# A change to a kernel

A Trainium2 kernel in raw Bass. Each change is traced through the code before it is run; then its result is given, and at the end why.

## The inputs

From the reference program:

~~~python
D_MODEL = 1024
BATCH = 1
SEQ = 256
DEPTH = 1
D_MIX = D_MODEL
ATTN_WIDTH = D_MIX // 2
CONV_WIDTH = D_MIX - ATTN_WIDTH
N_HEADS = 8
HEAD_DIM = ATTN_WIDTH // N_HEADS
CONV_KERNEL = 31
MOBA_BLOCK = 256
MOBA_TOPK = 3
Q_CHUNK = 64
ROPE_THETA = 10000.0
D_FF = -(-8 * D_MODEL // (3 * 256)) * 256
EPS = 1e-6
D_IN = 3 * ATTN_WIDTH + 2 * CONV_WIDTH
DEPTH_2 = 2
CHUNK = 64
HEAD_DIM_2 = 64
D_FF_2 = 2816
Q_BLOCK = 128
DSA_Q_BLOCK = 32
A_HEADS = D_MODEL // (4 * HEAD_DIM_2)
A_VDIM = 2 * HEAD_DIM_2
B_HEADS = D_MODEL // (2 * HEAD_DIM_2)
IDX_HEADS = 8
IDX_DIM = 32
TOPK_MAX = 256
C_HEADS = D_MODEL // HEAD_DIM_2
C_LEFT_CHUNKS = 8
MAX_REL = 256
REL_TABLE = MAX_REL + CHUNK
MIX_WIDTH = A_HEADS * A_VDIM + B_HEADS * HEAD_DIM_2
EVEN_SIZES = (2 * A_HEADS * HEAD_DIM_2, 2 * A_HEADS * HEAD_DIM_2, A_HEADS * A_VDIM,
              B_HEADS * HEAD_DIM_2, B_HEADS * HEAD_DIM_2, B_HEADS * HEAD_DIM_2,
              IDX_HEADS * IDX_DIM, IDX_DIM, IDX_HEADS)
def setup_inputs(seed=0):
    out = dict(first_inputs(seed))
    for name, value in second_inputs(seed + 1).items():
        if name != "x":
            out[name + "_2"] = value
    return out
def setup_inputs(seed=0):
    import zlib
    import numpy as np
    out = dict(_drawn_inputs(seed))
    spreads = {}
    factors = {'q_norm_g': 7.378,
     'k_norm_g': 6.8,
     'even_subln_2': 64.0,
     'odd_rel_bias_2': 4.661,
     'glu_b': 2.872,
     'conv_ln_g': 3.061,
     'norm2_g': 3.788,
     'norm_g_2': 3.266}
    for name, (base, spread) in spreads.items():
        noise = np.random.default_rng([zlib.crc32(name.encode()), seed]).standard_normal(out[name].shape)
        drawn = base * np.exp(spread * noise) if base else spread * noise
        out[name] = __import__('jax').numpy.asarray(drawn.astype(out[name].dtype))
    for name, factor in factors.items():
        out[name] = (out[name] * factor).astype(out[name].dtype)
    return out
~~~

## The kernel

This version passes the check below. Parts that the changes do not touch are left out, as marked.

~~~python
import math
from contextlib import ExitStack
import numpy as np
import concourse.bass as bass
from concourse import mybir
F32 = mybir.dt.float32
F32R = mybir.dt.float32r
ALU = mybir.AluOpType
ACT = mybir.ActivationFunctionType
AX = mybir.AxisListType
P = 128
S = 256
# ... lines 13 to 46 left out
def build(nc, a, out, phases):
    stack = ExitStack()
    with stack:
        def sb(name, shape, dt=F32):
            return stack.enter_context(nc.sbuf_tensor(name, shape, dt))
        def sem(name):
            return stack.enter_context(nc.semaphore(name))
# ... lines 54 to 69 left out
        mean_w = sb("mean_w", [P, P])
# ... lines 71 to 75 left out
        bank = [psum[:, i, :] for i in range(8)]
# ... lines 77 to 138 left out
                V["L"] = attention_plan(
                    16, lambda h: heads64((aq, bq)[h // 8], h % 8), lambda h: heads64((ak, bk)[h // 8], h % 8),
                    lambda h, kt: (av[:, kt, 128 * (h // 2):128 * (h // 2) + 128] if h < 8
                                   else bv[:, kt, 64 * h - 512:64 * h - 512 + wide4(h)]),
                    lambda h, t: (bank[6 + h % 2][:, 256 * t + 128 * (h // 2 % 2):256 * t + 128 * (h // 2 % 2) + 128] if h < 8
                                  else bank[4 + h // 4][:, 256 * t + 64 * (h % 4):256 * t + 64 * (h % 4) + wide4(h)]),
                    lambda h, t: (table_mask(masks[:, 384:512], masks[:, 256:512]) if h < 8
                                  else table_mask(sel[:, 0:128], sel[:, 128:384]))(h, t), h0)
                V["L"].update(qz=(wv(2304, S), wv(9872, S)), q2=lambda h: (aq, bq)[h // 8][:, h % 8 // 2, :],
                              k2=lambda h: (ak, bk)[h // 8][:, h % 8 // 2, :], z0=0)
                h0 += 16
                w = a["even_w_in_2"][0]
                at = 3 * HW
                turned = lambda c0, dst, i: (w, c0 + UC * i, UC, ("rope", 64, dst[:, 2 * i:2 * i + 2, :], None))
                val = lambda c0, dst, i: (w, c0 + UC * i, UC, ("v", dst[:, :, UC * i:UC * (i + 1)]))
                ph["units"] = [(w, 6 * HW, UC, ("rope", 32, iq, None)), (w, 6 * HW + UC, 40, ("tail", 32, ik, None)),
                               turned(0, aq, 0), turned(HW, ak, 0), val(2 * HW, av, 0), turned(0, aq, 1), turned(HW, ak, 1), val(2 * HW, av, 1),
                               turned(at, bq, 0), turned(at + HW, bk, 0), val(at + 2 * HW, bv, 0),
                               turned(at, bq, 1), turned(at + HW, bk, 1), val(at + 2 * HW, bv, 1)]
                ph["bank"] = [0, 1, 2, 3] + [j % 2 for j in range(10)]
                ph["w_out"] = a["even_w_out_2"][0]
            else:
                q, k, v = wv(2304, 8, S), wv(4352, 8, S), wv(6400, T, D)
                bias = wv(8448, 4, 256)
                V = dict(bias=bias, q=q, k=k, o=[wv(2304 + 512 * g, T, 256) for g in range(4)])
                def reversed_bias(h, t):
                    n = P * (t + 1)
                    b = bias[:, h % 4, 0:n]
                    return bass.AP(b.tensor, b.offset + n - 1, [list(b.ap[0]), [-1, n]])
                V["L"] = attention_plan(16, lambda h: heads64(q, h), lambda h: heads64(k, h),
                                        lambda h, kt: v[:, kt, 64 * h:64 * h + wide4(h)],
                                        lambda h, t: bank[6 + h // 4 % 2][:, 256 * t + 64 * (h % 4):256 * t + 64 * (h % 4) + wide4(h)],
                                        reversed_bias, h0, bias=True)
                V["L"].update(qz=(wv(9472, S), wv(9728, S)), q2=lambda h, q=q: q[:, h // 2, :], k2=lambda h, k=k: k[:, h // 2, :], z0=16)
                h0 += 16
                w = a["odd_w_in_2"][0]
                ph["units"] = ([(w, 2 * D + UC * i, UC, ("v", v[:, :, UC * i:UC * (i + 1)])) for i in range(4)]
                               + [(w, D * kind + UC * i, UC, ("c",)) for i in range(4) for kind in range(2)])
                ph["w_out"] = a["odd_w_out_2"][0]
            ph["views"] = V
        raw_in = [sem(f"raw_in{i}") for i in range(RAWS)]
        half_in = sem("half_in")
        half_hi = sem("half_hi")
        half_lo = sem("half_lo")
        line_in = sem("line_in")
        ones_set = sem("ones_set")
        g_spread = sem("g_spread")
        setup_in = [sem(f"setup_in{i}") for i in range(3)]
        x_in = [sem(f"x_in{t}") for t in range(T)]
        ident_in = sem("ident_in")
        summed0 = sem("summed0")
        yg_done = sem("yg_done")
        glu_ok = sem("glu_ok")
        tap_made = sem("tap_made")
        tap_added = sem("tap_added")
        spread_ok = sem("spread_ok")
        halves_out = sem("halves_out")
        diff_ok = sem("diff_ok")
        hi_done = sem("hi_done")
        lo_done = sem("lo_done")
        unit_used = sem("unit_used")
        consts_set = sem("consts_set")
        params_T = sem("params_T")
        params_ok = sem("params_ok")
        x_ready = sem("x_ready")
        sq_done = sem("sq_done")
        ms_ready = sem("ms_ready")
        rstd_ready = sem("rstd_ready")
        xn_ready = sem("xn_ready")
        x_T = sem("x_T")
        t_hi_ok = sem("t_hi_ok")
        t_lo_ok = sem("t_lo_ok")
        silu_done = sem("silu_done")
        prod_done = sem("prod_done")
        gate_part = sem("gate_part")
        gate_sum = sem("gate_sum")
        up_part = sem("up_part")
        up_sum = sem("up_sum")
        prodhi_done = sem("prodhi_done")
        prodlo_done = sem("prodlo_done")
# ... lines 219 to 224 stand in the diff
        f_T = sem("f_T")
        dve_step = sem("dve_step")
        bank_free = [sem(f"bank_free{i}") for i in range(4)]
        roped = sem("roped")
        rope_T = sem("rope_T")
        rope_kept = sem("rope_kept")
        conv_ok = sem("conv_ok")
        qsq_read = sem("qsq_read")
        diag_made = sem("diag_made")
        piece_done = sem("piece_done")
        side_ok = sem("side_ok")
        setup_done = sem("setup_done")
        mean_ok = sem("mean_ok")
        cen_ok = sem("cen_ok")
        sq4_ok = sem("sq4_ok")
        var_ok = sem("var_ok")
        z_ok = sem("z_ok")
        swish_ok = sem("swish_ok")
        qsq_ok = sem("qsq_ok")
        s_done = sem("s_done")
        nmax_ok = sem("nmax_ok")
        p_done = sem("p_done")
        pt_done = sem("pt_done")
        qz_ok = sem("qz_ok")
        ikz_ok = sem("ikz_ok")
        pt_kept = sem("pt_kept")
        o_done = sem("o_done")
        o_ready = sem("o_ready")
        o_T = sem("o_T")
        idx_done = sem("idx_done")
        idx_relu = sem("idx_relu")
        idx_added = sem("idx_added")
        bias_in = [sem(f"bias_in{i}") for i in range(4)]
        bias_set = sem("bias_set")
        lam_sum = sem("lam_sum")
        lam_exp = sem("lam_exp")
        out_done = sem("out_done")
        n_units = n_ffn = n_rope = n_rstd = n_lo = n_x = 0
        widths = {}
        uses = [0] * 4
        for ph in phases:
            ph["n0"] = n_units
            if ph["kind"] == "ffn":
                ph["f"] = n_ffn
                n_ffn += 1
                n_units += 3 * CHUNKS
            elif ph["kind"] == "mix":
                ph["r0"] = n_rope
                n_rope += sum(u[3][0] in ("rope", "tail") for u in ph["units"])
                ph["left"] = []
                for j, u in enumerate(ph["units"]):
                    widths[n_units + j] = u[2]
                    if ph["which"] == "odd" and j >= 4:
                        continue
                    b = ph.setdefault("bank", [j % 4 for j in range(12)])[j]
                    uses[b] += 1
                    ph["left"].append(uses[b])
                n_units += len(ph["units"]) + 4
            ph["after"] = n_units
            ph["lo0"] = n_lo
            if ph.get("take") in ("add", "post"):
                ph["x0"] = n_x
                n_x += 2 * T
            n_lo += {"edge": 2 * T * (ph.get("g") is not None), "ffn": 0, "mix": 4}[ph["kind"]]
            n_rstd += {"edge": T * (ph.get("take") == "post") + T * (ph.get("g") is not None), "ffn": 0,
                       "mix": {"first": 5, "even": 2}.get(ph.get("which"), 0)}[ph["kind"]]
            ph["rstd"] = n_rstd
        N_UNITS = n_units
        for ph, following in zip(phases, phases[1:]):
            ph["xb"] = (0, 2) if following["kind"] == "ffn" else (6, 4)
            if ph["kind"] == "edge":
                following["edge"] = ph
                ph["lend"] = following.get("which") == "even"
            else:
                ph["next"], following["early"] = following, ph["kind"] == "ffn"
        GLU_B, DW_B, LN_G, LN_B = 0, 8, 12, 16
        PARTS = CHUNKS + 1
        WIDE = CHUNKS - 3
        def col_src(w, c0, nc_=UC):
            return w.rearrange("(k p) n -> p k n", p=P)[:, :, bass.ds(c0, nc_)]
# ... lines 305 to 325 left out
        def _(sp):
# ... lines 327 to 332 left out
            for ph in phases:
                n = ph["n0"]
                if ph["kind"] == "mix":
                    for w, c0, width, _ in ph["units"]:
# ... lines 337 to 359 left out
        def _(act):
# ... lines 361 to 784 left out
        def _(pool):
# ... lines 786 to 789 left out
            nc.gpsimd.memset(minus_half[:, :], -0.5).then_inc(consts_set, 1)
            nc.gpsimd.memset(mean_w[:, :], 1.0 / HW).then_inc(consts_set, 1)
            pool.wait_ge(consts_set, 2)
# ... lines 793 to 915 left out
        def _(pe):
# ... lines 917 to 922 left out
                nc.tensor.matmul(o, lh, rl, start=False, stop=False)
                return nc.tensor.matmul(o, ll, rh, start=False, stop=stop)
            def w_cols(n, width=UC):
                v = [w[:, n % SLOTS, 0:KT * width].rearrange("p (k n) -> p k n", k=KT) for w in (w_hi, w_lo)]
                return v
            fresh = [0]
            def by_channels(n, b, turn=0):
                if n == 0:
                    pe.wait_ge(half_lo, 1)
                else:
                    pe.wait_ge(lo_done, n + 1 + turn * SLOTS)
                wh, wl = w_cols(n)
                for c in range(2):
                    for k in range(KT):
                        if n == 0 and c == 0 and k == KT // 2:
                            pe.wait_ge(lo_done, 1)
                        mm = three(bank[b][:, c * S:(c + 1) * S], wh[:, k, c * P:(c + 1) * P], wl[:, k, c * P:(c + 1) * P],
                                   t_hi[:, k, :], t_lo[:, k, :], k == 0, k == KT - 1)
                mm.then_inc(unit_used, 1)
            def tile_ready(t, k):
                if k % 4 == 0:
                    pe.wait_ge(t_lo_ok, fresh[0] + 2 * t + k // 4 + 1)
            def by_tokens_tile(n, b, t, width=UC, at=None):
                pe.wait_ge(lo_done, n + 1)
                wh, wl = w_cols(n, width)
                ts = slice(t * P, (t + 1) * P)
                at = t * UC if at is None else at
                for k in range(KT):
                    tile_ready(t, k)
                    mm = three(bank[b][:, at:at + width], t_hi[:, k, ts], t_lo[:, k, ts], wh[:, k, :], wl[:, k, :], k == 0, k == KT - 1)
                return mm
            def by_channels_wide(n, b, turn=0):
                pe.wait_ge(lo_done, n + 1 + turn * SLOTS)
                wh, wl = w_cols(n)
                for c in range(2):
                    o, cs = bank[b + c], slice(c * P, (c + 1) * P)
                    for k in range(KT):
                        mm = nc.tensor.matmul(o[:, :], wh[:, k, cs], t_both[:, k, :, :].rearrange("p a s -> p (a s)"),
                                              start=k == 0, stop=k == KT - 1)
                        if k == 0:
                            for j in range(KT):
                                nc.tensor.matmul(o[:, 0:S], wl[:, j, cs], t_hi[:, j, :], start=False, stop=False)
                mm.then_inc(unit_used, 1)
            def pair_cols(w, n, k):
                a, b = n % SLOTS, (n + 1) % SLOTS
                v = w[:, a, k * UC:(k + 1) * UC]
                return bass.AP(v.tensor, v.offset, [list(v.ap[0]), [(b - a) * UNIT, 2], [1, UC]])
            def by_tokens_pair(n, b, t, between=None):
                pe.wait_ge(lo_done, n + 2)
                ts = slice(t * P, (t + 1) * P)
                for k in range(KT):
                    tile_ready(t, k)
                    if between and k == KT // 2:
                        between()
                    mm = three(bank[b][:, :], t_hi[:, k, ts], t_lo[:, k, ts], pair_cols(w_hi, n, k), pair_cols(w_lo, n, k),
                               k == 0, k == KT - 1)
                return mm
            def by_halves(n, lh, ll, t):
                pe.wait_ge(lo_done, n + 1)
                wh, wl = [w[:, n % SLOTS, :].rearrange("p (r n) -> p r n", r=2) for w in (w_hi, w_lo)]
                for h in range(2):
                    for r in range(2):
                        mm = three(bank[2 * t + h][:, :], lh(r, t), ll(r, t), wh[:, r, h * 512:(h + 1) * 512],
                                   wl[:, r, h * 512:(h + 1) * 512], False, r == 1)
                    mm.then_inc(unit_used if h else last_half, 1)
            def by_rows(n, lh, ll, first=False, last=False, turn=0, tiles=range(T), rs=range(2)):
                pe.wait_ge(lo_done, n + 1 + turn * SLOTS)
                wh, wl = [w[:, n % SLOTS, :].rearrange("p (r n) -> p r n", r=2) for w in (w_hi, w_lo)]
                for r in rs:
                    for t in tiles:
                        for h in range(2):
                            mm = three(bank[2 * t + h][:, :], lh(r, t), ll(r, t), wh[:, r, h * 512:(h + 1) * 512],
                                       wl[:, r, h * 512:(h + 1) * 512], first and r == 0, last and r == 1)
                if 1 not in rs:
                    pass
                elif T - 1 in tiles:
                    mm.then_inc(unit_used, 1)
                elif last:
                    mm.then_inc(summed0, 1)
            def edge(ph):
# ... lines 1003 to 1012 stand in the diff
                    pe.wait_ge(setup_in[0], 16 * 2)
# ... lines 1014 to 1021 stand in the diff
                for k in range(KT):
                    if k % 4 == 0:
                        pe.wait_ge(xn_ready, nx(xn_ready))
                    mm = nc.tensor.transpose(bank[ph["xb"][t] + k // 4][:, (k % 4) * P:(k % 4 + 1) * P],
                                             xn[:, t, k * P:(k + 1) * P], ident[:, :])
                    if k % 4 == 3:
                        mm.then_inc(x_T, 1)
            def ffn(ph):
                n0, c0 = ph["n0"], PARTS * ph["f"]
                def down(n, c, part, turn=0, halves=False, **how):
                    pe.wait_ge(prodlo_done, c0 + part + 1 + turn * 2)
                    hi, lo = [lambda r, t, f=f: f[:, c % 2, r * S + t * P:r * S + (t + 1) * P] for f in (f_hi, f_lo)]
                    if halves:
                        by_halves(n, hi, lo, 1)
                    else:
                        by_rows(n, hi, lo, turn=turn, **how)
                def turn_f(part, b):
                    pe.wait_ge(prod_done, 1 + c0 + part + 1)
                    for t in range(T):
                        for c in range(2):
                            mm = nc.tensor.transpose(bank[4 + 2 * b][:, c * S + t * P:c * S + (t + 1) * P],
                                                     f_p[:, b, t * UC + c * P:t * UC + (c + 1) * P], ident[:, :])
                    mm.then_inc(f_T, 1)
                def turn_last(t):
                    pe.wait_ge(prod_done, 1 + c0 + CHUNKS + t)
                    for c in range(2):
                        mm = nc.tensor.transpose(bank[4 + t][:, c * P:(c + 1) * P], f_p[:, 0, t * UC + c * P:t * UC + (c + 1) * P], ident[:, :])
                    mm.then_inc(f_T, 1)
                def gate_up(c, i=0):
                    k = WIDE * ph["f"] + c - 2
                    if c > 2:
                        pe.wait_ge(gate_sum, k + i * 2)
                    by_channels_wide(n0 + 3 * c - 1, 4, i)
                    if c > 2:
                        pe.wait_ge(up_sum, k + i * 2)
                    else:
                        pe.wait_ge(prodlo_done, c0 + 2)
                    by_channels_wide(n0 + 3 * c, 6, i)
                by_tokens_pair(n0, 4, 0)
                by_tokens_tile(n0 + 2, 6, 0)
                turn_x(ph["edge"], 1)
                by_tokens_tile(n0 + 3, 6, 0, at=UC)
                by_tokens_pair(n0, 5, 1).then_inc(unit_used, 2)
                by_tokens_pair(n0 + 2, 7, 1, lambda: turn_f(0, 0)).then_inc(unit_used, 2)
                down(n0 + 4, 0, 0, first=True)
                turn_f(1, 1)
                gate_up(2)
                down(n0 + 7, 1, 1)
                with pe.Fori(0, CHUNKS // 2 - 2) as i:
                    for j in range(2):
                        gate_up(3 + j, i)
                        down(n0 + 10 + 3 * j, j, 2 + j, i)
                gate_up(CHUNKS - 2)
                down(n0 + 3 * (CHUNKS - 3) + 4, 0, CHUNKS - 3)
                last = CHUNKS - 1
                pe.wait_ge(gate_sum, WIDE * (ph["f"] + 1))
                for t in range(T):
                    by_tokens_pair(n0 + 3 * last - 1, 4 + t, t).then_inc(unit_used if t else half_used, 2 if t else 1)
                    down(n0 + 3 * last + 1, last - 1, last - 1, tiles=(t,), rs=(0,))
                    turn_last(t)
                    down(n0 + 3 * last + 1, last - 1, last - 1, tiles=(t,), rs=(1,))
                    if t:
                        turn_x(ph["next"], 0)
                    down(n0 + 3 * last + 2, last, last + t, last=True, tiles=(t,), halves=t and ph["next"]["g"] is None)
            def turn_rope(V, role, b):
                r = nx(roped) - 1
                pe.wait_ge(roped, r + 1)
                for p in range(1 if role[0] == "tail" else 2):
                    for t in range(T):
                        mm = nc.tensor.transpose(bank[b][:, p * S + t * P:p * S + (t + 1) * P],
                                                 V["qr"][:, r % 2, t, p * P:(p + 1) * P], ident[:, :])
                mm.then_inc(rope_T, 1)
            def first_four(ph, then={}):
                n0 = ph["n0"]
                for j in range(4):
                    if ph["left"][j] > 1:
                        pe.wait_ge(bank_free[j], ph["left"][j] - 1)
                for j in range(4):
                    if j == 2:
                        pe.wait_ge(x_ready, ph["edge"]["x0"] + 3)
# ... lines 1102 to 1316 left out
            def mix_first(ph):
# ... lines 1318 to 1388 left out
                for ct in range(4):
                    mm = nc.tensor.matmul(bank[4][:, 0:S], mean_w[:, :], V["acc"][:, ct, :], start=ct == 0, stop=ct == 3)
# ... lines 1391 to 1395 left out
                for t in range(T):
                    for ct in range(4):
                        mm = nc.tensor.matmul(bank[4][:, S + t:S + t + 1], V["sq"][:, ct, t * P:(t + 1) * P], mean_w[:, 0:1],
# ... lines 1399 to 1423 left out
        def _(dve):
# ... lines 1425 to 1587 left out
            def rope_parts(ph, j, tab):
                _, _, width, role = ph["units"][j]
# ... lines 1590 to 1788 left out
            def mix_even(ph):
# ... lines 1790 to 1796 left out
                def take(n):
                    for _ in range(n):
# ... lines 1799 to 1977 left out
~~~

## The check

Each version is built for the chip and then run in the instruction-level simulator with its race detector on. The run must end, and the outputs must be finite and agree with the reference within bounds. A version can fail by a data race, a semaphore race, a deadlock, NaN or inf, wrong values, a read of memory that it has not written, or a refusal by the build. The simulator fills memory that was never written with NaN and refuses most reads of bytes that still belong to an earlier tile.

## Change 1, to the kernel above

~~~diff
--- before.py
+++ after.py
@@ -219,6 +219,7 @@
         grow_in = sem("grow_in")
         gpre_in = sem("gpre_in")
         half_used = sem("half_used")
+        mean_set = sem("mean_set")
         last_half = sem("last_half")
         first_half_done = sem("first_half_done")
         qk_kept = sem("qk_kept")
@@ -1003,10 +1004,13 @@
                 if ph["g"] is None:
                     return
                 if ph["take"] == "input":
+                    pe.wait_ge(mean_set, 1)
+                    keep_running(3, 2)
                     pe.wait_ge(ones_set, 1)
                     pe.wait_ge(line_in, 16)
                     for h in range(2):
                         nc.tensor.matmul(bank[h][:, :], ones, g_line[:, h * 512:(h + 1) * 512], start=True, stop=True).then_inc(g_spread, 1)
+                    keep_running(3, 5)
                     pe.wait_ge(ident_in, 16)
                     turn_x(ph, 0)
                     turn_x(ph, 1)
@@ -1014,8 +1018,12 @@
                     for b, v in enumerate((p_rows, w_rows)):
                         n = v.shape[0]
                         nc.tensor.transpose(bank[2 + b][:, 0:n], v, ident[0:n, 0:n]).then_inc(params_T, 1)
+                    keep_running(1, 7)
                 fresh[0] = seen.get(id(t_lo_ok), 0)
                 nx(t_lo_ok, 2 * T)
+            def keep_running(b, n):
+                for _ in range(n):
+                    nc.tensor.matmul(bank[b][:, 0:P], mean_w[:, :], mean_w[:, :], start=True, stop=True)
             def turn_x(ph, t):
                 if ph["g"] is None:
                     return
~~~

### Trace

1. The diff, in order.
 - Hunk 1 declares a semaphore, `mean_set = sem("mean_set")`, between `half_used` and `last_half`.
 - Hunk 2, in the tensor queue's `edge(ph)` for `take == "input"`: adds `pe.wait_ge(mean_set, 1)`, `keep_running(3, 2)` before the `ones_set` wait, and `keep_running(3, 5)` after the two spread matmuls. It touches PSUM bank 3 and reads `mean_w`.
 - Hunk 3 adds `keep_running(1, 7)` after the parameter transposes (bank 1), and defines `keep_running(b, n)`: n matmuls `mean_w.T @ mean_w` into `bank[b][:, 0:P]`.

2. Names and shapes. `keep_running` is defined after `edge` but in the same enclosing function, and it is looked up only when `edge` is called. `mean_w` is `sb("mean_w", [P, P])`, F32, so stationary and moving are both 128 by 128. The output is 128 fp32 columns, 512 bytes, inside one 2 KiB bank. Both operands are in SBUF and the output is in PSUM. Each matmul has `start=True, stop=True`, so nothing is accumulated onto old bytes. The operands are legal.

3. Who writes `mean_w` before the first read? The Pool queue does: `nc.gpsimd.memset(mean_w[:, :], 1.0 / HW).then_inc(consts_set, 1)`. The new matmuls on the tensor queue need a wait that covers it, and the only new one ahead of them is `pe.wait_ge(mean_set, 1)`.

4. Who raises `mean_set`? The memset of `minus_half` increments `consts_set`, and so does the memset of `mean_w`; Pool then does `pool.wait_ge(consts_set, 2)`. Neither names `mean_set`. The three hunks add no `then_inc(mean_set, ...)`.

5. Could an increment stand in a part left out? The name `mean_set` first comes into being in hunk 1, and unchanged lines belong to a version that had no such variable and passed. The hunk offsets agree: hunk 2 moves from 1003 to 1004, one line, which is exactly the one line of hunk 1. So no line was added between the two, where the Pool block stands. After hunk 3 no further hunk exists, so the vector block adds nothing either. Increments of `mean_set` in the whole program: zero.

6. Could the wait be met by its starting value? The wait asks for at least 1. The kernel's other first waits, such as `pe.wait_ge(ones_set, 1)` and `pe.wait_ge(line_in, 16)`, count up from 0. With no increment, `mean_set` stays at 0 and 0 is below 1.

7. Is the wait reached? It stands under `ph["take"] == "input"` with `ph["g"]` present, the branch that spreads the gain line with `g_spread` and transposes the parameters. Those products are what the setup of the input edge consists of, so the branch runs on the tensor queue at the start of the program.

8. What stops behind it. The tensor queue issues neither the two `g_spread` matmuls, nor `turn_x(ph, 0)` and `turn_x(ph, 1)` with their `x_T` increments, nor the `params_T` transposes. Whatever waits on `g_spread`, `x_T` or `params_T` stays blocked, and all later matmuls sit in the same queue. The outputs cannot be completed.

9. Remaining places. Bank 3 in `keep_running(3, 2)` and `keep_running(3, 5)`: the later `nc.tensor.transpose(bank[2 + b][:, 0:n], ...)` with b = 1 overwrites bank 3 from the same queue, and matmuls land in program order, so the dummy values are replaced on the columns used. The first reader of bank 3 is presumably behind `params_T`; its lines are left out.

10. Bank 1 in `keep_running(1, 7)`: bank 1 held the spread gain of h = 1, which another engine reads after `g_spread`. Is that read over before the seven matmuls? `xn_ready` waits in `turn_x` may imply it, but the vector and scalar lines are left out, so this is open. The Trainium skill's PSUM page makes two engines on one bank and quadrant at the same time an error. It would arise only past the wait of step 6.

11. Weighing. The wait on `mean_set` with no increment anywhere is certain on every schedule and comes before any new matmul. The possible conflict on bank 1 lies behind it and cannot be met. The forecast is a hang of the tensor queue at its first new instruction.

Verdict before the run: it deadlocks (chance of passing: 2 in 100).

### Result

The version deadlocked.

~~~text
DeadlockException: Deadlock detected!
simulate(): machine quiescent with 21 timeline(s) still parked — deadlock:
  The program has branches, so an instruction said to be still to come may never run.
  Core 0: PE is stuck at I-2388 (Matmult
~~~

## Trying a fix

Steps 4 to 6 hold: PE, parked at I-2388 (Matmult, where the message is cut), likely carries the unmet `mean_set` wait. The repair must order PE behind the `mean_w` memset; waiting for `consts_set` at 2 uses its existing increment and leaves every count unchanged.

~~~diff
--- before.py
+++ after.py
@@ -220,5 +220,4 @@
         gpre_in = sem("gpre_in")
         half_used = sem("half_used")
-        mean_set = sem("mean_set")
         last_half = sem("last_half")
         first_half_done = sem("first_half_done")
@@ -1005,5 +1004,5 @@
                     return
                 if ph["take"] == "input":
-                    pe.wait_ge(mean_set, 1)
+                    pe.wait_ge(consts_set, 2)
                     keep_running(3, 2)
                     pe.wait_ge(ones_set, 1)
~~~

Both Pool memsets raise `consts_set`, so 2 covers `mean_w`, and Pool increments placed after its own wait for 2 are ordered after those counted. An increment from another queue in a left-out line could race. The other risk is bank 1: `keep_running(1, 7)` needs the gain's reads finished, which the `xn_ready` waits likely ensure. Bank 3 is overwritten by PE in queue order. A pass is more likely than not. Chance of passing: 82 in 100.

The patched version passed the check.

The run confirms that the wait is now met and that the checker finds nothing further; it was not run on a chip. The patch cures the fault: the count of 2 needs both printed memsets, provided that no left-out line raises `consts_set` before them, so PE also waits for `minus_half`, which Pool's own wait covers as well. No matmul of the change is given up. That the bank 1 reads end in time was a guess at left-out lines; the pass agrees with it.

## Why change 1 failed

The deciding rule comes from the code: a wait needs an increment that can reach its count, and it orders a read only if an increment that the wait needs comes after the write of those bytes has completed, as when the write itself raises the semaphore. Before the change the input edge had no such wait and did not read `mean_w`; the printed reads stood later, in `mix_first`. A chip would hang as well: the Trainium skill's page "Debugging Trainium Hangs" lists unsatisfiable semaphore waits among the causes.

The trace in hindsight. Steps 4 to 6 decided it. Step 5 rightly used the diff itself to exclude an increment in a part left out. The shape count in step 2 holds.

Step 9 left the reader of bank 3 to a presumption and step 10 left the reader of bank 1 open, both because of left-out lines. The patched version keeps `keep_running(3, 5)` and `keep_running(1, 7)` unchanged, and its pass shows that the checker found no conflict on banks 3 and 1. The lines that order the bank 1 reader are not printed.

To carry over. When a change adds a semaphore and a wait on it, find the increment in the same diff, and compare it with the semaphore that the producer of the awaited bytes already raises.
